# A change to a kernel

A Trainium2 kernel in Tile. Each change is traced through the code before it is run; then its result is given, and at the end why.

## The inputs

From the reference program:

~~~python
D_MODEL = 1024
BATCH = 1
SEQ = 1024
DEPTH = 2
CHUNK = 64
Q_BLOCK = 128
N_EVEN = (DEPTH + 1) // 2
N_ODD = DEPTH // 2
MLA_HEADS = 8
MLA_Q_LORA = 384
MLA_KV_LORA = 256
MLA_NOPE = 64
MLA_ROPE = 32
MLA_V = 64
SB_HEADS = 8
SB_HEAD_DIM = 64
SB_W = SB_HEADS * SB_HEAD_DIM
AB_WIDTH = MLA_HEADS * MLA_V + SB_W
AB_IN = MLA_Q_LORA + MLA_KV_LORA + MLA_ROPE + 3 * SB_W + AB_WIDTH
DIFF_HEADS = 8
DIFF_HEAD_DIM = 64
DIFF_QK = DIFF_HEADS * 2 * DIFF_HEAD_DIM
DIFF_WIDTH = DIFF_HEADS * 2 * DIFF_HEAD_DIM
DIFF_IN = 2 * DIFF_QK + 2 * DIFF_WIDTH
REL_BUCKETS = 32
REL_MAX_DIST = 128
ROPE_THETA = 10000.0
NORM_EPS = 1e-6
SUBLN_EPS = 1e-5
NEG_INF = -1e30
kernel_name = 'hybrid_mla_stickbreak_diffattn_encoder'
_drawn_inputs = setup_inputs
def setup_inputs(seed: int = 0) -> dict:
    key = jax.random.key(seed)
    ks = jax.random.split(key, 24)
    nrm = lambda k, shape, s: jax.random.normal(k, shape, jnp.float32) * s
    D = D_MODEL
    return {
        'x': nrm(ks[0], (BATCH, SEQ, D), 1.0),
        'c': nrm(ks[1], (BATCH, D), 1.0),
        'pos_offset': (jax.random.randint(ks[2], (BATCH,), 0, 64) * CHUNK).astype(jnp.int32),
        'rel_bias_table': nrm(ks[3], (REL_BUCKETS, DIFF_HEADS), 0.5),
        'ada_w': nrm(ks[4], (DEPTH, D, 3 * D), D ** -0.5),
        'ada_b': nrm(ks[5], (DEPTH, 3 * D), 0.01),
        'norm_g': 1.0 + nrm(ks[6], (DEPTH, D), 0.01),
        'final_g': 1.0 + nrm(ks[7], (D,), 0.01),
        'ab_w_in': nrm(ks[8], (N_EVEN, D, AB_IN), D ** -0.5),
        'ab_q_norm_g': 1.0 + nrm(ks[9], (N_EVEN, MLA_Q_LORA), 0.01),
        'ab_kv_norm_g': 1.0 + nrm(ks[10], (N_EVEN, MLA_KV_LORA), 0.01),
        'ab_w_uq': nrm(ks[11], (N_EVEN, MLA_Q_LORA, MLA_HEADS * (MLA_NOPE + MLA_ROPE)), MLA_Q_LORA ** -0.5),
        'ab_w_ukv': nrm(ks[12], (N_EVEN, MLA_KV_LORA, MLA_HEADS * (MLA_NOPE + MLA_V)), MLA_KV_LORA ** -0.5),
        'ab_w_out': nrm(ks[13], (N_EVEN, AB_WIDTH, D), AB_WIDTH ** -0.5),
        'dif_w_in': nrm(ks[14], (N_ODD, D, DIFF_IN), D ** -0.5),
        'dif_lam_q1': nrm(ks[15], (N_ODD, DIFF_HEAD_DIM), 0.1),
        'dif_lam_k1': nrm(ks[16], (N_ODD, DIFF_HEAD_DIM), 0.1),
        'dif_lam_q2': nrm(ks[17], (N_ODD, DIFF_HEAD_DIM), 0.1),
        'dif_lam_k2': nrm(ks[18], (N_ODD, DIFF_HEAD_DIM), 0.1),
        'dif_subln_g': 1.0 + nrm(ks[19], (N_ODD, 2 * DIFF_HEAD_DIM), 0.01),
        'dif_w_out': nrm(ks[20], (N_ODD, DIFF_WIDTH, D), DIFF_WIDTH ** -0.5),
    }
def setup_inputs(seed=0):
    import zlib
    import numpy as np
    out = dict(_drawn_inputs(seed))
    spreads = {}
    factors = {'ada_b': 4.59,
     'norm_g': 8.0,
     'final_g': 34.347,
     'ab_q_norm_g': 8.0,
     'ab_kv_norm_g': 8.0,
     'dif_lam_q1': 4.693,
     'dif_lam_k1': 6.304,
     'dif_lam_q2': 4.985,
     'dif_lam_k2': 8.0,
     'dif_subln_g': 64.0,
     'rel_bias_table': 3.043}
    for name, (base, spread) in spreads.items():
        noise = np.random.default_rng([zlib.crc32(name.encode()), seed]).standard_normal(out[name].shape)
        drawn = base * np.exp(spread * noise) if base else spread * noise
        out[name] = __import__('jax').numpy.asarray(drawn.astype(out[name].dtype))
    for name, factor in factors.items():
        out[name] = (out[name] * factor).astype(out[name].dtype)
    return out
~~~

## The kernel

This version passes the check below. Parts that the changes do not touch are left out, as marked.

~~~python
import math
from contextlib import ExitStack
import numpy as np
import concourse.bass as bass
import concourse.tile as tile
from concourse import mybir
from concourse.masks import make_identity
from concourse._compat import with_exitstack
F32 = mybir.dt.float32
F32R = mybir.dt.float32r
BF16 = mybir.dt.bfloat16
I32 = mybir.dt.int32
AF = mybir.ActivationFunctionType
ALU = mybir.AluOpType
AX = mybir.AxisListType
PSUM = bass.MemoryType.PSUM
DRAM = bass.MemoryType.DRAM
P = 128
D = 1024
S = 1024
KC = D // P
NT = S // P
NB_AB = 22
NEG = -1e30
ORDER = (4, 0, 5, 1, 6, 2, 7, 3)
ORDER_SEQ = (0, 1, 4, 2, 3, 5, 6, 7)
LAM_INIT = 0.8 - 0.6 * math.exp(-0.3)
NREL = 1152
NZB = 4
VB0 = 2
EH = "pool"
EL = "pool"
N_FILL = (3, 3, 2, 3, 2, 3, 4, 4)
QB1 = 3
N_AHEAD = ((0, "vs", 1), (1, "zt", 2), (2, "w_st", 2), (3, "w_st", 2))
SC = "aava"
WLO = ("vec", "vec", "vec", "pool", "pool")
PT1 = 3
MFT = (2, 3)
ZB1 = 2
INV_FREQ = (
# ... lines 42 to 46 left out
BUCKET_STARTS = (
# ... lines 48 to 52 left out
def _two_pi_parts():
    rest = 2.0 * math.pi
    parts = []
    for _ in range(3):
        m, e = math.frexp(rest)
        part = math.ldexp(math.floor(m * 1024.0) / 1024.0, e)
        parts.append(part)
        rest -= part
    parts.append(rest)
    return parts
@with_exitstack
def kernel_body(ctx, tc, a, out):
    nc = tc.nc
    mm = nc.tensor.matmul
    def dma(dst, src):
        dst = dst.bitcast(F32) if dst.dtype == F32R else dst
        src = src.bitcast(F32) if src.dtype == F32R else src
        return nc.sync.dma_start(dst, src)
    const = ctx.enter_context(tc.tile_pool(name="const", bufs=1))
    wpool = ctx.enter_context(tc.tile_pool(name="wpool", bufs=2))
    rpool = ctx.enter_context(tc.tile_pool(name="rpool", bufs=16))
    dram = ctx.enter_context(tc.tile_pool(name="dram", bufs=1, space=DRAM))
    ps_s = ctx.enter_context(tc.tile_pool(name="ps_s", bufs=3, space=PSUM))
    ps_t = ctx.enter_context(tc.tile_pool(name="ps_t", bufs=2, space=PSUM))
    ps_v = ctx.enter_context(tc.tile_pool(name="ps_v", bufs=1, space=PSUM))
    ps_d = ctx.enter_context(tc.tile_pool(name="ps_d", bufs=2, space=PSUM))
    def res(name, dt=F32R):
        return rpool.tile([P, S], dt, name=name, tag="res")
    def s_bank():
        return ps_s.tile([P, 512], F32, name="sc", tag="sc")
    def t_bank():
        return ps_t.tile([P, 512], F32, name="tr", tag="tr")
    def v_bank():
        return ps_v.tile([P, 512], F32, name="pv", tag="pv")
    def d_bank():
        return ps_d.tile([P, 512], F32, name="psd", tag="psd")
    zs_d = dram.tile([4, P, S], F32, name="zs_d")
    yh_d = [dram.tile([8, P, S], F32, name=f"yh{i}_d") for i in range(2)]
    yl_d = [dram.tile([8, P, S], F32, name=f"yl{i}_d") for i in range(2)]
    cqh_d = dram.tile([3, P, S], F32, name="cqh_d")
    cql_d = dram.tile([3, P, S], F32, name="cql_d")
    ckh_d = dram.tile([2, P, S], F32, name="ckh_d")
    ckl_d = dram.tile([2, P, S], F32, name="ckl_d")
    tq_d = dram.tile([2, P, S], F32, name="tq_d")
    rq_d = dram.tile([NT, P], F32, name="rq_d")
    rkv_d = dram.tile([NT, P], F32, name="rkv_d")
    krot_d = dram.tile([P, S], F32, name="krot_d")
    xp_d = dram.tile([S, D], F32, name="xp_d")
    x1_d = dram.tile([S, D], F32, name="x1_d")
    rel_r = dram.tile([8, NREL], F32, name="rel_r")
    rel_d = dram.tile([8, 24, NREL], F32, name="rel_d")
    rin_d = dram.tile([8, NT, P], F32, name="rin_d")
    rst_d = dram.tile([8, NT, P], F32, name="rst_d")
    gate_d = dram.tile([2, D], F32, name="gate_d")
    smalls = const.tile([P, 82], F32, name="smalls")
# ... lines 108 to 110 left out
    identf = const.tile([P, P], F32, name="identf")
    make_identity(nc, identf)
    identb = const.tile([P, P], BF16, name="identb")
    make_identity(nc, identb)
    ones_sq = const.tile([P, P], F32, name="ones_sq")
    nc.gpsimd.memset(ones_sq, 1.0)
    ones = ones_sq[:, 0:1]
    mask_sb = const.tile([P, P], BF16, name="mask_sb")
# ... lines 119 to 121 left out
    mask_ch = const.tile([P, P], BF16, name="mask_ch")
    nc.gpsimd.memset(mask_ch, 0.0)
    nc.gpsimd.memset(mask_ch[0:64, 64:128], NEG)
    modc = [const.tile([P, 16], F32, name=f"modc{i}") for i in range(2)]
    gsc = [const.tile([P, 8], F32, name=f"gsc{i}") for i in range(2)]
    c_act = const.tile([P, 8], F32, name="c_act")
    neglam = const.tile([P, 1], F32, name="neglam")
    subgl = const.tile([P, 1], F32, name="subgl")
    def sub(eng, out_, x_, y_):
        return (nc.vector if eng == "vec" else nc.gpsimd).tensor_tensor(out_, x_, y_, op=ALU.subtract)
    def split(hi, lo, src, eng_hi="act", eng_lo="vec"):
        if eng_hi == "act":
            nc.scalar.copy(hi, src)
        else:
            (nc.vector if eng_hi == "vec" else nc.gpsimd).tensor_copy(hi, src)
        return sub(eng_lo, lo, src, hi.bitcast(F32))
    def wprep(src, n=1024, eng_hi="act", eng_lo="pool", alloc=None):
        st = wpool.tile([P, 1024], F32, name="w_st", tag="w_st")
        dma(st[:, :n], src)
        alloc = alloc or (lambda name: wpool.tile([P, 1024], F32R, name=name, tag=name))
        hi, lo = alloc("w_hi"), alloc("w_lo")
        split(hi[:, :n], lo[:, :n], st[:, :n], eng_hi, eng_lo)
        return hi[:, :n], lo[:, :n]
    def mm3(ps, sh, sl, mh, ml, start, stop):
        mm(ps, sh, mh, start=start, stop=False)
        mm(ps, sh, ml, start=False, stop=False)
        mm(ps, sl, mh, start=False, stop=stop)
    def dense_fm(w, rhs, evac, bank=None):
        wh, wl = (t.rearrange("p (k c) -> p k c", c=P) for t in w)
        nk = len(rhs)
        for half in range(2):
            ps = (bank or d_bank)()
            sl = slice(half * 512, half * 512 + 512)
            for k in range(nk):
                mm3(ps, wh[:, k, :], wl[:, k, :], rhs[k][0][:, sl], rhs[k][1][:, sl], k == 0, k == nk - 1)
            evac(ps, half, sl)
    def rstd_cols(pool, ss, n, scale, eps, name, extra=None, bufs=2):
        h, r, t = (pool.tile([P, n], F32, name=name + x, tag=name + x, bufs=bufs) for x in "hrt")
        if extra is None:
            nc.vector.tensor_scalar(h, ss, scale, eps, op0=ALU.mult, op1=ALU.add)
        else:
            nc.vector.scalar_tensor_tensor(t, extra, eps, extra, op0=ALU.mult, op1=ALU.mult)
            nc.vector.scalar_tensor_tensor(h, ss, scale, t, op0=ALU.mult, op1=ALU.add)
        ri = r.bitcast(I32)
        nc.vector.tensor_scalar(ri, h.bitcast(I32), 1, None, op0=ALU.logical_shift_right)
        nc.vector.tensor_scalar(ri, ri, -1, 0x5F3759DF, op0=ALU.mult, op1=ALU.add)
        nc.vector.tensor_scalar(h, h, -0.5, None, op0=ALU.mult)
        for _ in range(3):
            nc.vector.tensor_mul(t, r, r)
            nc.vector.tensor_mul(t, t, h)
            nc.vector.scalar_tensor_tensor(r, t, 1.5, r, op0=ALU.add, op1=ALU.mult)
        return r
    def row_out(pool, cols, n, dst, bank):
        tr = bank()
        nc.tensor.transpose(tr[0:n, 0:P], cols, identf)
        row = pool.tile([16, P], F32, name="row", tag="row", bufs=2)
        nc.vector.tensor_copy(row[0:n], tr[0:n, 0:P])
        dma(dst, row[0:n])
    def row_bc(src, n):
        o = src.rearrange("(o t) p -> o (t p)", o=1)
        if src.shape[0] == NT:
            return o.to_broadcast([n, S])
        return o.rearrange("o (b x) -> o b x", b=2).to_broadcast([n, 2, 256])
    def cols_bc(dg, cols, bank):
        ps = bank()
        for n in range(4):
            sl = slice(n * P, n * P + P)
            nc.vector.tensor_scalar(dg[:, sl], identf, cols[:, n:n + 1], None, op0=ALU.mult)
            mm(ps[:, sl], ones_sq, dg[:, sl], start=True, stop=True)
        return ps
    def row_sums(tile_of, nt, bank):
        ps = bank()
        for t in range(nt):
            mm(ps[:, t:t + 1], tile_of(t), ones, start=True, stop=True)
        return ps[:, 0:nt]
    def modulate(pool, hT, layer, k, sl, src, eng_hi, eng_lo, tag="hf", bufs=3):
        hf = pool.tile([P, 512], F32, name="hf", tag=tag, bufs=bufs)
        nc.scalar.activation(hf, src, AF.Identity, scale=gsc[layer][:, k:k + 1], bias=modc[layer][:, k:k + 1])
        return split(hT[k][0][:, sl], hT[k][1][:, sl], hf, eng_hi, eng_lo)
    def mod_finish(layer):
        nc.vector.tensor_scalar(gsc[layer], modc[layer][:, 8:16], 1.0, None, op0=ALU.add)
        nc.vector.tensor_mul(gsc[layer], gsc[layer], ng[:, layer * 8:layer * 8 + 8])
    def z_evac(z, func, scale):
        def evac(ps, half, sl):
            nc.scalar.activation(z[:, sl], ps, func, scale=scale)
            if func == AF.Sigmoid:
                nc.vector.tensor_mul(z[:, sl], z[:, sl], ps)
            else:
                nc.vector.scalar_tensor_tensor(z[:, sl], z[:, sl], 1.0, ps, op0=ALU.add, op1=ALU.mult)
        return evac
    def v_evac(vs, scale=None):
        def evac(ps, half, sl):
            if scale is None:
                nc.scalar.copy(vs[:, sl], ps)
            else:
                nc.vector.tensor_mul(vs[:, sl], ps, scale[:, sl])
        return evac
    def v_rows(vs, hi, lo, n):
        for g in range(2):
            tr = t_bank()
            for j in range(4):
                nc.tensor.transpose(tr[:, j * P:(j + 1) * P], vs[:, (4 * g + j) * P:(4 * g + j + 1) * P], identf)
            src = tr.rearrange("p (t e d) -> p t e d", t=4, e=n)
            nc.scalar.copy(hi(g), src)
            sub("vec", lo(g), src, hi(g).bitcast(F32))
    def v_pair(vs, vt):
        v_rows(vs, lambda g: vt[:, 4 * g:4 * g + 4, 0::3, :], lambda g: vt[:, 4 * g:4 * g + 4, 1:3, :], 2)
    def pieces(i):
        L = P * (i + 1)
        if i < 4:
            return [(0, L, max(256, L))]
        return [(0, 512, 512), (512, L - 512, max(256, L - 512))]
    def scores(i, pairs, mask):
        q = slice(i * P, i * P + P)
        got = []
        for lo_, n, nn in pieces(i):
            ps = s_bank()
            diag = mask is not None and lo_ <= i * P < lo_ + n
            for m, (st, mv) in enumerate(pairs):
                mm(ps[:, :nn], st[:, q], mv[:, lo_:lo_ + nn], start=m == 0, stop=not diag and m == len(pairs) - 1)
            if diag:
                mm(ps[:, i * P - lo_:i * P - lo_ + P], identb, mask, start=False, stop=True)
            got.append((ps[:, :n], slice(lo_, lo_ + n)))
        return got
    def transpose_chunk(c, pa, pb):
        tiles = []
        for j in range(c + 1):
# ... lines 249 to 255 left out
            th = pools["pt"].tile([P, 512], F32R, name="pt_h", tag="pt_h")
            tl = pools["pt"].tile([P, 512], F32R, name="pt_l", tag="pt_l")
# ... lines 258 to 262 left out
        return tiles
    def pv_chunk(dst, tiles, passes):
        n = len(tiles)
        for j, tt in enumerate(tiles):
            for m in range(2):
                kb = 2 * j + 1 - m
                ps_ = passes(kb)
                for x, (st, w) in enumerate(ps_):
                    mm(dst, st, tt[w][:, m * 256:m * 256 + 256],
                       start=j == 0 and m == 0 and x == 0,
                       stop=j == n - 1 and m == 1 and x == len(ps_) - 1)
# ... lines 274 to 291 left out
    def w_tile(i):
        if i < 4:
            return pools["pw"].tile([P, 512], F32, name="f0", tag="f0", bufs=2)
        return pools["pw"].tile([P, 1024], F32, name="g0", tag="g0", bufs=3)
    def u_tile(i):
        if i < 4:
            return pools["pu"].tile([P, 514], F32, name="f1", tag="f1", bufs=2)
        return pools["pu"].tile([P, 1026], F32, name="g1", tag="g1", bufs=2)
    def qk_dense(w, hT, b_t, bank=None):
        a_t = pools["qk"].tile([P, S], F32R, name="qk_a", tag="qk_a")
        k_t = pools["qk"].tile([P, S], F32R, name="qk_k", tag="qk_k")
        def evac(ps, half, sl):
            split(a_t[:, sl], k_t[:, sl], ps, "act", "vec")
        dense_fm(w, hT, evac, bank)
        dma(b_t[0:64], k_t[0:64])
        dma(k_t[0:64], a_t[64:128])
        dma(a_t[64:128], a_t[0:64])
        return a_t, b_t, k_t
    def zero_lo(n, pool):
        ts = [pool.tile([P, S], F32R, name=f"qk_b{j}", tag=f"qk_b{j}", bufs=1) for j in range(n)]
        for t_ in ts:
            nc.gpsimd.memset(t_[64:128].bitcast(F32), 0.0)
        return ts
    def half_passes(vt, e):
        st = lambda kb: vt[:, kb, 2 * e:2 * e + 2, :].rearrange("p s d -> p (s d)")
        return lambda kb: [(st(kb), 0), (st(kb), 1)]
    def par_view(ap, par, seq=False):
        if seq:
            return halves(ap[:, 512 * par:512 * par + 512])
        return ap.rearrange("p (b c x) -> p c b x", b=2, c=2)[:, par]
    def halves(ap):
        return ap.rearrange("p (b x) -> p b x", b=2)
    def col(i, seq=False):
        return i if seq else (i // 2) % 2 * 4 + i // 4 * 2 + i % 2
    def put_y(layer, blk, par, y, keep, pool, tag_h, tag_l, bufs):
        if keep is not None:
            split(halves(keep[par][0]), halves(keep[par][1]), y, "act", "vec")
            return
        yh = pool.tile([P, 512], F32R, name="yh", tag=tag_h, bufs=bufs)
        yl = pool.tile([P, 512], F32R, name="yl", tag=tag_l, bufs=bufs)
        split(halves(yh), halves(yl), y, "act", "pool")
        dma(par_view(yh_d[layer][blk], par), halves(yh))
        dma(par_view(yl_d[layer][blk], par), halves(yl))
    def keep_y():
        return [(pools["qk"].tile([P, S], F32R, name="y_h", tag="qk_a")[:, :512],
                 pools["qk"].tile([P, S], F32R, name="y_l", tag="qk_k")[:, :512]) for _ in range(2)]
    def finish_half(pool, pv, par, e, ot, seq=False):
        mine = slice(0, 64) if e == 0 else slice(64, 128)
        other = slice(64, 128) if e == 0 else slice(0, 64)
        cp = pool.tile([P, 512], F32, name="cp", tag="cp", bufs=1)
        nc.scalar.copy(cp[mine], pv[other])
        nc.vector.tensor_tensor(par_view(ot, par, seq)[mine], halves(pv)[mine], halves(cp)[mine], op=ALU.add)
    def load_wo(layer, half, f2s, alloc, gate, eng):
        wo = {}
        for f2 in f2s:
            st = wpool.tile([P, 1024], F32, name="w_st", tag="w_st")
# ... lines 348 to 357 left out
    def load_y(layer, t, f0, n, pool=None):
        yt = []
        for src, nm in ((yh_d[layer], "hi"), (yl_d[layer], "lo")):
            if pool is None:
                y_ = wpool.tile([P, 1024], F32R, name="w_" + nm, tag="w_" + nm)
            else:
                y_ = pool.tile([P, 4 * P], F32R, name="y_" + nm, tag="y_" + nm, bufs=2)
            y_ = y_.rearrange("p (f c) -> p f c", c=P)[:, :n, :]
            dma(y_, src[f0:f0 + n, :, t * P:t * P + P].rearrange("f p c -> p f c"))
            yt.append(y_)
        return {f0 + j: (yt[0][:, j, :], yt[1][:, j, :]) for j in range(n)}
    def rows_of(y2, t, f, seq=False):
        o = col(t, seq) % 4 * P
        return {f: tuple(y_[:, o:o + P] for y_ in y2[col(t, seq) // 4])}
    def cycle_bank():
        cyc[0] += 1
        return (s_bank, s_bank, s_bank, d_bank, d_bank)[cyc[0] % 5]()
    def out_half(ys, wo, fs, x_, xr, bank):
        ps = bank()
        for n, f in enumerate(fs):
            mm3(ps, ys[f][0], ys[f][1], wo[f][0], wo[f][1], n == 0, n == len(fs) - 1)
        nc.vector.tensor_tensor(x_, ps, xr, op=ALU.add)
    def load_gate(pool, layer, half, tag="gate", bufs=1):
        g = pool.tile([P, 512], F32, name="gate", tag=tag, bufs=bufs)
        dma(g, gate_d[layer:layer + 1, half * 512:half * 512 + 512].to_broadcast([P, 512]))
        return g
    pools = {}
    cyc = [0]
    FIN_BANK = (t_bank, s_bank)
    NLD = 6
    hT = [(res(f"h0h{k}"), res(f"h0l{k}")) for k in range(KC)]
    with tc.tile_pool(name="a0", bufs=1, reuse_waits="tile") as a0:
        sgc = a0.tile([P, 8], F32, name="sgc")
        nc.scalar.activation(sgc, c_sb, AF.Sigmoid)
        nc.vector.tensor_mul(c_act, c_sb, sgc)
        cb = a0.tile([P, D], F32, name="cb", tag="cs")
        dma(cb, a["c"].to_broadcast([P, D]))
        csg = a0.tile([P, D], F32, name="csg", tag="junkd")
# ... lines 396 to 398 left out
        def ada_load(k):
            ada_st[k] = a0.tile([P, 2, D], F32, name="ada_st", tag="ld", bufs=NLD)
            return dma(ada_st[k].rearrange("p i d -> p (i d)"), a["ada_t"][k - 1] if k else a["ada_0"])
        def wide(name, tag):
            return a0.tile([P, S], F32, name=name, tag=tag, bufs=4)
        def x_load(g):
            ts = []
            for t in range(4 * g, 4 * g + 4):
                xt = wide("xt", "ab"[g])
                dma(xt, a["x"][t * P:t * P + P, :])
                ts.append(xt)
            return ts
        def x_norm(xts):
            ss = a0.tile([P, 4], F32, name="ss", tag="ss", bufs=2)
            for j, xt in enumerate(xts):
                junk = a0.tile([P, D], F32, name="junk", tag="junk")
                nc.scalar.activation(junk, xt, AF.Square, accum_out=ss[:, j:j + 1])
            rs = rstd_cols(a0, ss, 4, 1.0 / D, 1e-6, "rc")
            for j, xt in enumerate(xts):
                if SC[j] == "a":
                    nc.scalar.activation(xt, xt, AF.Copy, scale=rs[:, j:j + 1])
                else:
                    last = nc.vector.tensor_scalar(xt, xt, rs[:, j:j + 1], None, op0=ALU.mult)
            return last
        def dots(st):
            m = a0.tile([P, 2], F32, name="adm", tag="adm", bufs=4)
            for n in range(2):
                junk = a0.tile([P, D], F32, name="junkd", tag="junkd")
                nc.vector.tensor_tensor_reduce(junk, st[:, n, :], cb, op0=ALU.mult, op1=ALU.add, scale=1.0, scalar=0.0,
                                               accum_out=m[:, n:n + 1])
            return m
        def ada_block(k):
            m = dots(ada_st[k]) if k else a0_ps
            nc.vector.tensor_tensor(modc[0][:, k::8], m, adab[:, k:16:8], op=ALU.add)
            return nc.vector.scalar_tensor_tensor(gsc[0][:, k:k + 1], modc[0][:, 8 + k:9 + k], 1.0, ng[:, k:k + 1],
                                                  op0=ALU.add, op1=ALU.mult)
        def x_mod(g, k, xts, lo):
            tr = t_bank()
            for j in range(4):
                nc.tensor.transpose(tr[:, j * P:(j + 1) * P], xts[j][:, k * P:(k + 1) * P], identf)
            hf = a0.tile([P, 512], F32, name="hf", tag="hf", bufs=3)
            sl = slice(g * 512, g * 512 + 512)
            nc.scalar.activation(hf, tr, AF.Identity, scale=gsc[0][:, k:k + 1], bias=modc[0][:, k:k + 1])
            hi = nc.scalar.copy(hT[k][0][:, sl], hf)
            return sub(lo, hT[k][1][:, sl], hf, hT[k][0][:, sl].bitcast(F32)), hi
        in_a0 = lambda tag, bufs: (lambda t_: (lambda name: t_[:, 0 if name == "w_hi" else 1, :]))(
            a0.tile([P, 2, 1024], F32R, name="wl", tag=tag, bufs=bufs))
        wl = []
        def w_load(b):
            alloc = (lambda name: wpool.tile([P, 1024], F32R, name=name, tag=name)) if b < 2 else \
                in_a0("acc", 1) if b == 2 else in_a0("ld", NLD)
            hi, lo = alloc("w_hi"), alloc("w_lo")
            st = wpool.tile([P, 1024], F32, name="w_st", tag="w_st") if b < 2 else wide("wst", "b")
            dma(st, a["w0"][16 + b])
            split(hi, lo, st, "act", WLO[b])
            wl.append(tuple(t_.rearrange("p (k c) -> p k c", c=P) for t_ in (hi, lo)))
        x0 = x_load(0)
        ada_load(0)
        a0_ps = v_bank()[:, 0:2]
        st0 = ada_st[0].rearrange("p i d -> p (i d)").rearrange("p (k i c) -> p k i c", i=2, c=P)
        for n in range(2):
            for k in range(KC):
                mm(a0_ps[:, n:n + 1], st0[:, k, n, :], c_act[:, k:k + 1], start=k == 0, stop=k == KC - 1)
        normed = x_norm(x0)
        with tc.issue_after(normed.ins):
            known = ada_block(0)
            x_mod(0, 0, x0, "vec")
            with tc.issue_after(known.ins):
                for b in (0, 1):
                    w_load(b)
                ada_load(1)
                for b in (2, 3):
                    w_load(b)
                ada_load(2)
                w_load(4)
        loaded = ada_load(3)
        with tc.issue_after(loaded.ins):
            x1 = x_load(1)
        fb = [s_bank(), s_bank(), s_bank(), d_bank(), d_bank()]
        for k in range(KC):
            if k + 1 < KC:
                known = ada_block(k + 1)
                _, done = x_mod(0, k + 1, x0, "vec")
                if k + 4 < KC:
                    held = ada_load(k + 4)
            if k == 2:
                with tc.issue_after(known.ins), tc.issue_after(done.ins):
                    x_norm(x1)
            for b in range(5):
                mm3(fb[b], wl[b][0][:, k, :], wl[b][1][:, k, :], hT[k][0][:, :512], hT[k][1][:, :512], k == 0, k == KC - 1)
        sqt = {}
        def latent_evac(b, half, ps):
            sl = slice(half * 512, half * 512 + 512)
            if b % 2 == 0:
                sqt[half, b // 2] = wide("lsq", "ab"[half])
            gain, hi_d, lo_d, j = (qg, cqh_d, cql_d, b) if b < 3 else (kvg, ckh_d, ckl_d, b - 3)
            nc.scalar.activation(sqt[half, b // 2][:, b % 2 * 512:b % 2 * 512 + 512], ps, AF.Square)
            lh = a0.tile([P, 512], F32R, name="lat_h", tag="lat_h", bufs=2)
            ll = a0.tile([P, 512], F32R, name="lat_l", tag="lat_l", bufs=2)
            nc.scalar.activation(lh, ps, AF.Copy, scale=gain[:, j:j + 1])
            nc.vector.scalar_tensor_tensor(ll, ps, gain[:, j:j + 1], lh.bitcast(F32), op0=ALU.mult, op1=ALU.subtract)
            dma(hi_d[j][:, sl], lh)
            return dma(lo_d[j][:, sl], ll)
        for k in range(KC):
            ready, _ = x_mod(1, k, x1, "vec")
        for b in range(5):
            latent_evac(b, 0, fb[b])
        for b in range(5):
            ps = (s_bank, d_bank)[b % 2]()
            for k in range(KC):
                mm3(ps, wl[b][0][:, k, :], wl[b][1][:, k, :], hT[k][0][:, 512:], hT[k][1][:, 512:], k == 0, k == KC - 1)
            latent_evac(b, 1, ps)
        with tc.issue_after(ready.ins):
            pos_i = a0.tile([P, 1], I32, name="pos_i")
            dma(pos_i, a["pos"].to_broadcast([P, 1]))
            pos_f = a0.tile([P, 1], F32, name="pos_f")
            nc.vector.tensor_copy(pos_f, pos_i)
            ar = a0.tile([P, S], F32, name="ar", tag="ld", bufs=NLD)
            dma(ar, a["arange"].to_broadcast([P, S]))
            cs = a0.tile([P, S], F32, name="cs", tag="cs")
            nred = a0.tile([P, S], F32, name="nred", tag="junkd")
            nc.vector.tensor_scalar(ar, ar, pos_f, cst[:, 0:1], op0=ALU.add, op1=ALU.mult)
            nc.vector.tensor_scalar(nred, ar, 1.0 / (2.0 * math.pi), cst[:, 1:2], op0=ALU.mult, op1=ALU.add)
            nc.vector.tensor_scalar(nred, nred, 12582912.0, None, op0=ALU.add)
            nc.vector.tensor_scalar(nred, nred, -12582912.0, None, op0=ALU.add)
            for part in _two_pi_parts():
                nc.vector.scalar_tensor_tensor(ar, nred, -part, ar, op0=ALU.mult, op1=ALU.add)
            nc.vector.tensor_scalar(ar, ar, cst[:, 2:3], 3.1415925, op0=ALU.add, op1=ALU.min)
            nc.vector.tensor_scalar(ar, ar, -3.1415925, None, op0=ALU.max)
            nc.scalar.activation(cs, ar, AF.Sin, scale=cst[:, 3:4])
            lamt = a0.tile([P, 4, 64], F32, name="lamt", tag="ld", bufs=NLD)
            dma(lamt.rearrange("p n d -> p (n d)"), a["lam"].to_broadcast([P, 256]))
            lj = a0.tile([P, 2, 64], F32, name="lj")
            nc.vector.tensor_mul(lj, lamt[:, 0::2, :], lamt[:, 1::2, :])
            le = a0.tile([P, 2], F32, name="le")
            nc.vector.reduce_sum(le, lj, axis=AX.X)
            nc.scalar.activation(le, le, AF.Exp)
            nc.vector.tensor_tensor(neglam, le[:, 1:2], le[:, 0:1], op=ALU.subtract)
            nc.vector.tensor_scalar(neglam, neglam, -LAM_INIT, None, op0=ALU.add)
            nc.vector.tensor_scalar(subgl, subg, 0.5 * (1.0 - LAM_INIT), None, op0=ALU.mult)
        tab = a0.tile([32, 8], F32, name="tab")
        dma(tab, a["tab"])
        rows = a0.tile([8, NREL], F32, name="rows", tag="junk")
        for s3 in range(3):
            cl = slice(s3 * 384, s3 * 384 + 384)
            oh = a0.tile([32, 512], F32, name="oh", tag="hf", bufs=3)
            dma(oh[:, :384], a["onehot"][:, cl])
            ps = t_bank()
            mm(ps[0:8, :384], tab, oh[:, :384], start=True, stop=True)
            nc.scalar.mul(rows[:, cl], ps[0:8, :384], 8.0)
        dma(rel_r, rows)
        gt = a0.tile([P, 16], F32, name="gt")
        def ada_rest():
            bias = adab.rearrange("p (i n) -> p i n", n=8)
            for n in range(2):
                dst, b_ = ((gt, bias[:, 2::3, :]), (modc[1], bias[:, 3:5, :]))[n]
                dst = dst.rearrange("p (i n) -> p i n", n=8)
                for k in range(KC):
                    st = a0.tile([P, 2, D], F32, name="ada_st", tag="ld", bufs=NLD)
                    dma(st.rearrange("p i d -> p (i d)"), a["ada_r"][n, k])
                    nc.vector.tensor_tensor(dst[:, :, k], dots(st), b_[:, :, k], op=ALU.add)
                    yield k
        rest = ada_rest()
        def more(n):
            with tc.issue_after(ready.ins):
                for _ in range(n):
                    next(rest, None)
        def latent_norm(b0, n, row_d):
            part = lambda half, b: sqt[half, b // 2][:, b % 2 * 512:b % 2 * 512 + 512]
            for half in range(2):
                for b in range(b0 + 1, b0 + n):
                    nc.gpsimd.tensor_tensor(part(half, b0), part(half, b0), part(half, b), op=ALU.add)
            ss = row_sums(lambda t: part(t // 4, b0)[:, t % 4 * P:t % 4 * P + P], NT, v_bank)
            r = rstd_cols(a0, ss, NT, 1.0 / (n * P), 1e-6, "rl")
            row_out(a0, r, NT, row_d, v_bank)
        krt = wide("krt", "b")
        def kr_evac(ps, half, sl):
            nc.vector.tensor_mul(krt[:, sl], ps, cs[:, sl])
        latent_norm(0, 3, rq_d)
        latent_norm(3, 2, rkv_d)
        rqb = wide("rqb", "b")
        dma(rqb, row_bc(rq_d, P))
        more(3)
        te = wide("te", "a")
        nc.vector.tensor_copy(te[0:64], rqb[0:64])
        nc.vector.tensor_mul(te[64:128], rqb[64:128], cs[64:128])
        dma(tq_d[0], te)
        to = wide("to", "a")
        nc.vector.tensor_mul(to[0:64], rqb[0:64], cs[0:64])
        nc.vector.tensor_copy(to[64:128], rqb[64:128])
        dma(tq_d[1], to)
        with tc.issue_after(held.ins):
            wkr = wprep(a["w0"][21])
        dense_fm(wkr, hT, kr_evac, s_bank)
        more(2)
        krc = wide("krc", "b")
        for qd in range(4):
            o = qd ^ 1
            nc.scalar.copy(krc[32 * qd:32 * qd + 32], krt[32 * o:32 * o + 32])
        nc.gpsimd.tensor_tensor(krt, krt, krc, op=ALU.add)
        dma(krot_d, krt)
        more(2)
        for h in range(8):
            dma(rel_d[h], rel_r[h:h + 1, :].to_broadcast([24, NREL]))
        for b in range(NZB):
            z = wide("zb", "a")
            with tc.issue_after(held.ins):
                wz = wprep(a["w0"][8 + 4 + b])
            dense_fm(wz, hT, z_evac(z, AF.Sigmoid, 1.0), s_bank)
            dma(zs_d[b], z)
            more(4)
        more(16)
        row_out(a0, gt, 16, gate_d.rearrange("i (n p) -> (i n) p", p=P), t_bank)
        mod_finish(1)
    at0 = ExitStack()
    enter = lambda st, name, bufs, side="left": st.enter_context(
        tc.tile_pool(name=name, bufs=bufs, side=side, reuse_waits="tile"))
    pools["qk"] = enter(at0, "qk0", 2, "right")
    qkp = pools["qk"]
    atb = ExitStack()
    pools["pw"] = enter(atb, "pw0", 2)
    pools["pt"] = enter(atb, "pt0", 3)
    yp = enter(atb, "yp0", 2)
    mp = enter(atb, "mp", 1)
    sbp = ExitStack()
    pools["pu"] = enter(sbp, "pu0", 2)
    zp = enter(sbp, "zp0", 2)
    def v_tiles():
        vs = yp.tile([P, S], F32, name="vs", tag="vs", bufs=1)
        vt = yp.tile([P, NT, 4, 64], F32R, name="vt", tag="vt", bufs=VB0)
        return vs, vt
    qb = zero_lo(2, zp)
    for pr in range(4):
        ot = yp.tile([P, S], F32, name="ot", tag="ot", bufs=1)
        vs, vt = v_tiles()
        qk = [qk_dense(wprep(a["w0"][2 * pr]), hT, qb[0])]
        dense_fm(wprep(a["wv0"][pr]), hT, v_evac(vs))
        v_pair(vs, vt)
        zt = zp.tile([P, S], F32, name="zt", tag="zt")
        for e in range(2):
            a_t, b_t, k_t = qk[e]
            def sb_weights(i):
                L = P * (i + 1)
                u, w = u_tile(i), w_tile(i)
                nc.gpsimd.memset(u[:, L:L + 1], 1.0)
                for ps, sl in scores(i, [(a_t, k_t), (b_t, k_t)], mask_sb):
                    nc.scalar.activation(u[:, sl], ps, AF.Sigmoid, scale=-0.125)
                    nc.scalar.activation(w[:, sl], ps, AF.Sigmoid, scale=0.125)
                ur = u[:, 0:L][:, ::-1]
                nc.vector.tensor_tensor_scan(ur, ur, ur, 1.0, op0=ALU.mult, op1=ALU.bypass)
                nc.vector.tensor_mul(w[:, :L], w[:, :L], u[:, 1:L + 1])
                return w
            run_heads(sb_weights, half_passes(vt, e), lambda pv, par: finish_half(yp, pv, par, e, ot))
            if e == 0:
                qk.append(qk_dense(wprep(a["w0"][2 * pr + 1]), hT, qb[1]))
                dense_fm(wprep(a["w0"][8 + pr]), hT, z_evac(zt, AF.Sigmoid, 1.0))
        if pr < 4 - NZB:
            zm = zp.tile([P, S], F32, name="zt", tag="zt")
            dense_fm(wprep(a["w0"][12 + NZB + pr]), hT, z_evac(zm, AF.Sigmoid, 1.0))
            dma(zs_d[NZB + pr], zm)
        nc.gpsimd.tensor_mul(ot, ot, zt)
        for par in range(2):
            put_y(0, 4 + pr, par, par_view(ot, par), None, yp, "yh", "yl", 1)
    sbp.close()
    mla = ExitStack()
    wop = enter(at0, "wop", 4, "right")
    mf = enter(mla, "mf", 1)
    mscale = 96.0 ** -0.5
    ck, cq = [], []
    for b in range(2):
        ck.append((res(f"ckh{b}"), res(f"ckl{b}")))
        dma(ck[b][0], ckh_d[b])
        dma(ck[b][1], ckl_d[b])
    rkv = mp.tile([P, S], F32, name="rkv", tag="rkv")
    dma(rkv, row_bc(rkv_d, P))
    for b in range(3):
        cq.append((res(f"cqh{b}"), res(f"cql{b}")))
        dma(cq[b][0], cqh_d[b])
        dma(cq[b][1], cql_d[b])
    tq = [res(f"tqt{e}", F32) for e in range(2)]
    for e in range(2):
        dma(tq[e], tq_d[e])
    kst = [(res(f"ksh{e}"), res(f"ksl{e}")) for e in range(2)]
    rr = (slice(64, 128), slice(0, 64))
    nr = (slice(0, 64), slice(64, 128))
    for half in range(2):
        sl = slice(half * 512, half * 512 + 512)
        kr_t = mp.tile([P, 512], F32, name="kr_t", tag="mq_f", bufs=2)
        dma(kr_t, krot_d[:, sl])
        for e in range(2):
            split(kst[e][0][rr[e], sl], kst[e][1][rr[e], sl], kr_t[rr[e]], "act", "pool")
    wo_alloc = lambda n: wop.tile([P, S], F32R, name=n, tag="wo")
    def rows_part(half, wo, fs, src):
        sl = slice(half * 512, half * 512 + 512)
        for t in range(NT):
            ys = load_y(0, t, fs[0], len(fs), mf)
            xr = mf.tile([P, 512], F32, name="xr", tag="xr", bufs=2)
            dma(xr, src[t * P:t * P + P, sl])
            out_half(ys, wo, fs, xr, xr, d_bank)
            dma(xp_d[t * P:t * P + P, sl], xr)
            yield
    def fill():
        for half in range(2):
            yield from rows_part(half, load_wo(0, half, (2, 3), wo_alloc, load_gate(mf, 0, half, "xr", 2), nc.gpsimd), (4, 5, 6, 7), a["x"])
        yield from rows_part(0, wo_a, (0, 1, 2), xp_d)
    filler = fill()
    y_last = None
    def mla_prep(h):
        pr, e = divmod(h, 2)
        qh_ = qkp.tile([P, S], F32R, name="mq_h", tag="qk_a")
        ql_ = qkp.tile([P, S], F32R, name="mq_l", tag="qk_k")
        def q_evac(ps, half, sl):
            qt = mp.tile([P, 512], F32, name="mq_f", tag="mq_f", bufs=2)
            nc.vector.tensor_mul(qt, ps, tq[e][:, sl])
            split(qh_[:, sl], ql_[:, sl], qt, "act", "pool")
        def kn_evac(ps, half, sl):
            knp = mp.tile([P, 512], F32, name="kn_f", tag="mq_f", bufs=2)
            nc.vector.tensor_mul(knp, ps, rkv[:, sl])
            for e_ in range(2):
                split(kst[e_][0][nr[e_], sl], kst[e_][1][nr[e_], sl], knp[nr[e_]], "act", "pool")
        if e == 0:
            pair["wq"] = wprep(a["wuq"][pr], 768, EH, EL)
        dense_fm([w[:, e * 384:e * 384 + 384] for w in pair["wq"]], cq, q_evac)
        if e == 0:
            pair["ot"] = yp.tile([P, S], F32, name="ot", tag="ot", bufs=1)
            vs, pair["vt"] = v_tiles()
            wkv = wprep(a["wukv"][pr], 512, EH, EL)
            dense_fm([w[:, 0:256] for w in wkv], ck, v_evac(vs, rkv))
            dense_fm([w[:, 256:512] for w in wkv], ck, kn_evac)
            v_pair(vs, pair["vt"])
            pair["zt"] = mf.tile([P, S], F32, name="zt", tag="zt", bufs=1)
# ... lines 730 to 733 left out
    for h in range(8):
# ... lines 735 to 743 left out
        lst = mp.tile([P, NT], F32, name="lst", tag="lst", bufs=2)
        lst2 = mp.tile([P, 4], F32, name="lst2", tag="lst2", bufs=2)
        def mla_weights(i):
            w = w_tile(i)
            st = mp.tile([P, 3], F32, name="st", tag="st", bufs=4)
# ... lines 749 to 761 left out
        def mla_mid(par):
            c1 = slice(4 * par, 4 * par + 4)
            rl = mp.tile([P, 4], F32, name="rl", tag="rl", bufs=2)
            if not seq:
                nc.vector.tensor_tensor(lst[:, 4 * par + 2:4 * par + 4], lst[:, 4 * par + 2:4 * par + 4],
                                        lst2[:, 2 * par:2 * par + 2], op=ALU.add)
            elif par == 1:
                nc.vector.tensor_tensor(lst[:, 4:8], lst[:, 4:8], lst2, op=ALU.add)
            nc.vector.reciprocal(rl, lst[:, c1])
            row_out(mp, rl, 4, rin_d[h, c1], t_bank)
            rb = mp.tile([P, 512], F32, name="rb", tag="rb", bufs=1)
# ... lines 773 to 775 left out
        def mla_done(pv, par):
            finish_half(yp, pv, par, e, ot, seq)
            if e == 1:
                z_, o_ = par_view(zt, par, seq), par_view(ot, par, seq)
                nc.vector.tensor_tensor(o_, o_, z_, op=ALU.mult)
                put_y(0, pr, par, o_, y_last, yp, "yh", "yl", 1)
# ... lines 782 to 784 left out
        for _ in range(N_FILL[h]):
            next(filler)
    next(filler, None)
    wo_b = load_wo(0, 1, (0, 1), wo_alloc, load_gate(mf, 0, 1, "xr", 2), nc.gpsimd)
    hT = [(res(f"h1h{k}"), res(f"h1l{k}")) for k in range(KC)]
    xs = {}
    ssq = [mp.tile([P, 4], F32, name=f"ss{g}") for g in range(2)]
    def e_load(t):
        ys = load_y(0, t, 0, 3, mf if t % 4 in MFT else None)
        ys.update(rows_of(y_last, t, 3, True))
        return ys
    def e_left(t, bank):
        sl = slice(0, 512)
        out_half(rows_of(y_last, t, 3, True), wo_a, (3,), xs[t][:, sl], xs[t][:, sl], bank)
    def e_right(t, ys, bank):
        sl = slice(512, 1024)
        out_half(ys, wo_b, (0, 1, 2, 3), xs[t][:, sl], xs[t][:, sl], bank)
    def e_square(t, junk):
        dma(x1_d[t * P:t * P + P, :], xs[t])
        nc.scalar.activation(junk, xs[t], AF.Square, accum_out=ssq[t // 4][:, t % 4:t % 4 + 1])
    def e_norm(pool, ts):
        g, j = divmod(ts[0], 4)
        n = len(ts)
        rs = rstd_cols(pool, ssq[g][:, j:j + n], n, 1.0 / D, 1e-6, f"rd{n}", bufs=1)
        for t in ts:
            r = rs[:, t - ts[0]:t - ts[0] + 1]
            if t % 2:
                nc.scalar.activation(xs[t], xs[t], AF.Copy, scale=r)
            else:
                nc.vector.tensor_scalar(xs[t], xs[t], r, None, op0=ALU.mult)
    def e_mod(g, ks, bank, *hf):
        for k in ks:
            tr = bank()
            for j in range(4):
                nc.tensor.transpose(tr[:, j * P:(j + 1) * P], xs[4 * g + j][:, k * P:(k + 1) * P], identf)
            modulate(hf[0], hT, 1, k, slice(g * 512, g * 512 + 512), tr, "vec", "pool" if k % 2 else "vec", *hf[1:])
    xs[0] = yp.tile([P, D], F32, name="x1_0", tag="vs", bufs=1)
    xv = yp.tile([P, 2, D], F32, name="x1_v", tag="vt", bufs=VB0)
    xs[1], xs[2] = xv[:, 0, :], xv[:, 1, :]
    xs[3] = mp.tile([P, D], F32, name="x1_3", tag="rkv")
    junk = wpool.tile([P, 1024], F32, name="junk", tag="w_st")
# ... lines 826 to 834 left out
    with tc.tile_pool(name="c0", bufs=1, reuse_waits="tile") as c0:
        junk = c0.tile([P, D], F32, name="junk")
        e_norm(c0, range(4))
        for t in range(4, 8):
            xs[t] = c0.tile([P, D], F32, name=f"x1_{t}")
            dma(xs[t], xp_d[t * P:t * P + P, :])
            e_right(t, ys[t], s_bank)
        for t in range(4, 8):
            e_left(t, s_bank)
            e_square(t, junk)
        e_mod(0, range(KC), d_bank, c0)
# ... lines 846 to 859 left out
    for h in range(8):
        bank = s_bank if h == 0 else d_bank
        comps = []
        for c in range(2):
            comps.append(qk_dense(wprep(a["w1"][2 * h + c]), hT, qb[nq % QB1], bank))
            nq += 1
            if c == 0:
                vs = yp.tile([P, S], F32, name="vs", tag="vs")
                dense_fm(wprep(a["wv1"][h]), hT, v_evac(vs), bank)
                zt = yp.tile([P, S], F32, name="zt", tag="zt", bufs=ZB1)
                dense_fm(wprep(a["w1"][16 + h]), hT, z_evac(zt, AF.Tanh, 0.5), bank)
        v_t = yp.tile([P, NT, 2, 128], F32R, name="v_t", tag="v_t")
        v_rows(vs, lambda g: v_t[:, 4 * g:4 * g + 4, 0:1, :], lambda g: v_t[:, 4 * g:4 * g + 4, 1:2, :], 1)
        tz = yp.tile([P, S], F32, name="tz", tag="tz")
        rel = rel_d[h]
        dma(tz, bass.AP(tensor=rel.tensor, offset=rel.offset + 127, ap=[[NREL - 16, 8], [NREL - 1, 16], [1, S]]))
        nc.gpsimd.memset(tz[0:64, 960:1024], NEG)
        lst = yp.tile([P, NT], F32, name="lst", tag="lst", bufs=2)
        lst2 = yp.tile([P, 4], F32, name="lst2", tag="lst2", bufs=2)
        fin = []
        seq = h == 7
        def diff_weights(i):
            L = P * (i + 1)
            c1 = col(i, seq)
            st = yp.tile([P, 10], F32, name="st", tag="st", bufs=4)
            es = (u_tile(i), w_tile(i))
            for c in range(2):
# ... lines 887 to 889 left out
                for n, (ps, sl) in enumerate(got):
                    nc.vector.tensor_tensor_reduce(e_[:, sl], ps, tz[:, S - L + sl.start:S - L + sl.stop], op0=ALU.add,
                                                   op1=ALU.max, scale=1.0, scalar=-3e38, accum_out=st[:, n:n + 1])
                if i < 4:
# ... lines 894 to 899 left out
            nc.vector.scalar_tensor_tensor(st[:, 6:7], st[:, 5:6], neglam, lst[:, c1:c1 + 1], op0=ALU.mult,
                                           op1=ALU.mult)
            nc.vector.scalar_tensor_tensor(es[1][:, :L], es[1][:, :L], st[:, 6:7], es[0][:, :L], op0=ALU.mult, op1=ALU.add)
            return es[1]
        rb = yp.tile([P, S], F32, name="rb", tag="rb")
# ... lines 905 to 922 left out
        def diff_done(pv, par):
            ov = yp.tile([P, 512], F32, name="ov", tag="ov", bufs=2)
            nc.scalar.copy(ov, pv)
            sq = yp.tile([P, 512], F32, name="sq", tag="sq", bufs=2)
# ... lines 927 to 940 left out
    for pair_ in (N_AHEAD[0:2], N_AHEAD[2:4]):
        ys = {}
        for t, tag, bufs in pair_:
            ys[t] = load_y(1, t, 0, 6)
            ahead[t] = (wpool if tag == "w_st" else yp).tile([P, D], F32, name="xa", tag=tag, bufs=bufs)
# ... lines 946 to 951 left out
    with tc.tile_pool(name="e0", bufs=1, reuse_waits="tile") as e0:
        fg = e0.tile([P, D], F32, name="fg")
        dma(fg, a["final_g"].to_broadcast([P, D]))
        for t in range(NT):
            if t in ahead:
                xr, f0 = ahead[t], 6
            else:
                f0 = 0
                xr = e0.tile([P, D], F32, name="xr", tag="xr", bufs=4)
# ... lines 961 to 963 left out
            xn = e0.tile([P, D], F32, name="xn", tag="xn", bufs=3)
            ss = e0.tile([P, 2], F32, name="ss", tag="ss", bufs=2)
            junk = e0.tile([P, D], F32, name="junk", tag="junk", bufs=1)
# ... lines 967 to 970 left out
            s1 = e0.tile([P, 1], F32, name="s1", tag="s1", bufs=2)
            nc.vector.tensor_tensor(s1, ss[:, 0:1], ss[:, 1:2], op=ALU.add)
            r = rstd_cols(e0, s1, 1, 1.0 / D, 1e-6, "rg")
            for half in range(2):
# ... lines 975 to 978 left out
def _layout(inputs):
    f = {k: np.asarray(v) for k, v in inputs.items()}
    def blk(w):
        k = w.shape[0] // P
        return w.reshape(k, P, w.shape[1]).transpose(1, 0, 2).reshape(P, -1)
    def wo_blk(w):
        return w.reshape(4, 2, P, 2, 512).transpose(3, 0, 2, 1, 4).reshape(2, 4, P, 1024)
    def cols(v):
        return v.reshape(-1, P).T
    def rows(w):
        return w.transpose(2, 3, 1, 0).reshape(8, P, 2 * D)
# ... lines 990 to 995 left out
    blocks += [np.concatenate([kr, sw(kr), kr, sw(kr)], axis=1)]
    w0 = np.stack([blk(b) for b in blocks])
    wv0 = np.stack([blk(vs[:, b * P:b * P + P]) for b in range(4)])
    uq = f["ab_w_uq"][0].reshape(384, 8, 96)
# ... lines 1000 to 1018 left out
    for (s, b), (e, _) in zip(starts[:-1], starts[1:]):
        onehot[b, s + 1023:e + 1023] = 1.0
    cst = np.zeros((P, 4), np.float32)
    for p in range(P):
        is_cos = (p // 32) % 2 == 0
        cst[p] = (INV_FREQ[p % 16], 0.25 if is_cos else 0.0, math.pi / 2 if is_cos else 0.0,
                  1.0 if is_cos or p % 32 >= 16 else -1.0)
    arrays = {
        "x": f["x"][0], "pos": f["pos_offset"].reshape(1, 1), "tab": f["rel_bias_table"],
        "c": f["c"].reshape(1, D),
        "ada_0": blk(f["ada_w"][0, :, :2 * D].reshape(D, 2, 8, P)[:, :, 0].reshape(D, 2 * P)),
        "ada_t": rows(f["ada_w"][0, :, :2 * D].reshape(D, 2, 8, P))[1:],
        "ada_r": np.stack([rows(f["ada_w"][:, :, 2 * D:].transpose(1, 0, 2).reshape(D, 2, 8, P)),
                           rows(f["ada_w"][1, :, :2 * D].reshape(D, 2, 8, P))]),
        "ada_b": f["ada_b"], "final_g": f["final_g"].reshape(1, D),
        "smalls": np.concatenate([cols(f["c"][0]), cst, cols(f["ada_b"][0]), cols(f["ada_b"][1]), cols(f["norm_g"][0]),
                                  cols(f["norm_g"][1]), cols(f["ab_q_norm_g"][0]), cols(f["ab_kv_norm_g"][0]),
                                  cols(f["dif_subln_g"][0])], axis=1),
        "w0": w0, "wv0": wv0, "wuq": wuq, "wukv": wukv, "wo0": wo_blk(f["ab_w_out"][0]),
        "w1": np.stack(b1), "wv1": np.stack([blk(v[:, P * i:P * i + P]) for i in range(8)]),
        "wo1": wo_blk(f["dif_w_out"][0]),
# ... lines 1040 to 1043 left out
def kernel(**inputs):
# ... lines 1045 to 1049 left out
    for name, arr in arrays.items():
        aps[name] = nc.dram_tensor(f"in_{name}_dram", arr.shape, mybir.dt.from_np(arr.dtype), kind="ExternalInput").ap()
    out = nc.dram_tensor("out_0_dram", (S, D), F32, kind="ExternalOutput").ap()
    with tile.TileContext(nc, schedule_with_timeline_sim=True) as tc:
        kernel_body(tc, aps, out)
    r = run_bass_kernel_spmd(nc, [{f"in_{n}_dram": arr for n, arr in arrays.items()}], core_ids=[0])
    return np.asarray(r.results[0]["out_0_dram"]).reshape(1, S, D)
~~~

## The check

Each version is built for the chip and then run in the instruction-level simulator with its race detector on. The run must end, and the outputs must be finite and agree with the reference within bounds. A version can fail by a data race, a semaphore race, a deadlock, NaN or inf, wrong values, a read of memory that it has not written, or a refusal by the build. The simulator fills memory that was never written with NaN and refuses most reads of bytes that still belong to an earlier tile. Tile gives a tile its slot at its first write; tiles of one tag take their slots in the order in which the code first writes them, while other ready work may be reordered; a deadlock over slots is found when the kernel is built.

## Change 1, to the kernel above

~~~diff
--- before.py
+++ after.py
@@ -515,7 +515,7 @@
             nc.vector.tensor_copy(pos_f, pos_i)
             ar = a0.tile([P, S], F32, name="ar", tag="ld", bufs=NLD)
             dma(ar, a["arange"].to_broadcast([P, S]))
-            cs = a0.tile([P, S], F32, name="cs", tag="cs")
+            cs = wide("cs", "b")
             nred = a0.tile([P, S], F32, name="nred", tag="junkd")
             nc.vector.tensor_scalar(ar, ar, pos_f, cst[:, 0:1], op0=ALU.add, op1=ALU.mult)
             nc.vector.tensor_scalar(nred, ar, 1.0 / (2.0 * math.pi), cst[:, 1:2], op0=ALU.mult, op1=ALU.add)
@@ -555,14 +555,15 @@
                 dst = dst.rearrange("p (i n) -> p i n", n=8)
                 for k in range(KC):
                     st = a0.tile([P, 2, D], F32, name="ada_st", tag="ld", bufs=NLD)
-                    dma(st.rearrange("p i d -> p (i d)"), a["ada_r"][n, k])
-                    nc.vector.tensor_tensor(dst[:, :, k], dots(st), b_[:, :, k], op=ALU.add)
+                    with tc.issue_after((turned if n or k > 1 else held).ins):
+                        dma(st.rearrange("p i d -> p (i d)"), a["ada_r"][n, k])
+                    with tc.issue_after(turned.ins):
+                        nc.vector.tensor_tensor(dst[:, :, k], dots(st), b_[:, :, k], op=ALU.add)
                     yield k
         rest = ada_rest()
         def more(n):
-            with tc.issue_after(ready.ins):
-                for _ in range(n):
-                    next(rest, None)
+            for _ in range(n):
+                next(rest, None)
         def latent_norm(b0, n, row_d):
             part = lambda half, b: sqt[half, b // 2][:, b % 2 * 512:b % 2 * 512 + 512]
             for half in range(2):
@@ -571,14 +572,16 @@
             ss = row_sums(lambda t: part(t // 4, b0)[:, t % 4 * P:t % 4 * P + P], NT, v_bank)
             r = rstd_cols(a0, ss, NT, 1.0 / (n * P), 1e-6, "rl")
             row_out(a0, r, NT, row_d, v_bank)
-        krt = wide("krt", "b")
+        krt = wide("krt", "a")
         def kr_evac(ps, half, sl):
             nc.vector.tensor_mul(krt[:, sl], ps, cs[:, sl])
+        with tc.issue_after(held.ins):
+            wkr = wprep(a["w0"][21])
+        dense_fm(wkr, hT, kr_evac, s_bank)
         latent_norm(0, 3, rq_d)
         latent_norm(3, 2, rkv_d)
         rqb = wide("rqb", "b")
         dma(rqb, row_bc(rq_d, P))
-        more(3)
         te = wide("te", "a")
         nc.vector.tensor_copy(te[0:64], rqb[0:64])
         nc.vector.tensor_mul(te[64:128], rqb[64:128], cs[64:128])
@@ -587,17 +590,13 @@
         nc.vector.tensor_mul(to[0:64], rqb[0:64], cs[0:64])
         nc.vector.tensor_copy(to[64:128], rqb[64:128])
         dma(tq_d[1], to)
-        with tc.issue_after(held.ins):
-            wkr = wprep(a["w0"][21])
-        dense_fm(wkr, hT, kr_evac, s_bank)
-        more(2)
         krc = wide("krc", "b")
         for qd in range(4):
             o = qd ^ 1
             nc.scalar.copy(krc[32 * qd:32 * qd + 32], krt[32 * o:32 * o + 32])
         nc.gpsimd.tensor_tensor(krt, krt, krc, op=ALU.add)
-        dma(krot_d, krt)
-        more(2)
+        turned = dma(krot_d, krt)
+        more(4)
         for h in range(8):
             dma(rel_d[h], rel_r[h:h + 1, :].to_broadcast([24, NREL]))
         for b in range(NZB):
~~~

### Trace

**Step 1. The diff in order.**
- Hunk 1: `cs` goes from tag "cs" (one slot, shared with `cb`) to `wide("cs", "b")`, tag "b", 4 slots, same [128, 1024] F32 shape.
- Hunk 2: `ada_rest` puts each load behind `held` (n=0, k=0 or 1) or `turned` (all others), and wraps the dots in `issue_after(turned.ins)`. `more` loses its `issue_after(ready.ins)`.
- Hunk 3: `krt` goes from tag "b" to tag "a". The `wkr` load and `dense_fm` move ahead of both `latent_norm` calls. `more(3)` goes.
- Hunk 4: the old `wkr` block and two `more(2)` go. `turned` names the store to `krot_d`, and `more(4)` follows it.

**Step 2. Does tag "b" have room for `cs`?** First writes in code order: `wst` for w_load 2, 3, 4; four `xt` of `x_load(1)`; three `lsq` of half 1 (b = 0, 2, 4); `cs`; `rqb`; `krc`. The three `lsq` and `cs` take the four slots that the `xt` tiles give up. The `xt` tiles are last read by the transposes of `x_mod(1, 7, x1, ...)`, which need neither `cs` nor any latent result. `cs` must be first written after `lsq` for b=4, whose matmuls need `wl[4]` and `hT`, not `cs`. `rqb` needs a slot from an `lsq`. `sqt[1,0]` is last read in `latent_norm(0, 3)`, and that call feeds `rq_d`, which `rqb` loads, so the slot is already on its way. `krc` needs one more, given by `sqt[1,1]` or `sqt[1,2]` after `latent_norm(3, 2)`. That call does not read `krc`. Tag "b" has no cycle.

**Step 3. Does tag "a" have room for `krt`?** Order: four `xt` of `x_load(0)`; three `lsq` of half 0; `krt`; `te`; `to`; four `zb`. Three `lsq` and `krt` fill four slots. Is `krt` blocked by something behind it? Its first write is `nc.vector.tensor_mul(krt[:, sl], ps, cs[:, sl])`, which needs `wkr`, `hT` and `cs`; none needs `te` or `rqb`. `te` and `to` take slots of half-0 `lsq` tiles, released by the latent norms. The `zb` tiles take the remaining slot, then those released by the stores to `tq_d`, `krot_d` and `zs_d`. This closes on the reads listed.

**Step 4. What became of `cb`, the old holder of tag "cs"?** `dots` reads `cb` at `nc.vector.tensor_tensor_reduce(junk, st[:, n, :], cb, ...)`, including in `ada_rest`. In the former code `cs` could take that single slot only after all 16 later dots had finished with `cb`. If `cs` were still there, a dot that waits for `turned` would close a ring: `turned` needs `krt`, `krt` needs `cs`, `cs` needs `cb` released, and `cb` needs the dots. Hunk 1 removes the link: no later tile bears tag "cs", so `cb` stays live until the dots are done. The ring is open at `cs = wide("cs", "b")`.

**Step 5. Are `turned` and `held` bound when the generator uses them?** `rest = ada_rest()` only makes the generator. Its body first runs at `next(rest, None)`. The first call of `more` is `more(4)`, directly after `turned = dma(krot_d, krt)`, so the name is bound. `held` was last set at k=3 by `ada_load(7)`. Each `with` block ends before `yield k`, so no ordering context leaks outside the generator.

**Step 6. What do the ordering edges bind?** `issue_after` adds edges only for instructions on the named instruction's engine. `turned` is a sync DMA. The loads under it are bound: n=0, k=2 and later follow the `krot_d` store on that queue. The vector dots under `issue_after(turned.ins)` receive no edge; the block does nothing to them. Do the dots need it? Each reads `st`, `cb` and `adab` and writes `junkd`, `adm` and `dst`. The data dependency on the load of `st` orders them, and Tile emits that wait. A dot for k=0 or 1 may run before `turned`, which is harmless: `gt` and `modc[1]` are not inputs of the `krt` chain. Losing the `ready` edge removes a preference, since the dots read nothing that `ready` produces.

**Step 7. Tags "ld" and "junkd".** "ld" order, six slots: ada 0, ada 1, `wl[3]`, ada 2, `wl[4]`, ada 3 to 7, `ar`, `lamt`, then 16 `st`. `wl[3]` and `wl[4]` stay until the half-1 matmuls. The other four slots carry the ada tiles, released by `dots(ada_st[k])`, or by matmuls for k=0. `ar` now may stay until `cs` gets its "b" slot, which step 2 ties only to half-1 work. That work needs no further "ld" slot. The first two `st` loads may issue after `held`; their slots come from ada tiles, `ar` or `lamt`, none of which waits on them. "junkd": `nred` precedes every `junkd` of `ada_rest`, as the code writes them, and is last read by the reduction chain on `ar`, before the Sin. No cycle there.

**Step 8. Does the sync queue lock behind a later load?** The k=2 load sits behind `turned`; `turned` needs `krt` after `nc.gpsimd.tensor_tensor(krt, krt, krc, op=ALU.add)`. That needs `krc`, the latent norms' slots and the `wkr` load. The `rq_d`, `rkv_d`, `rqb` and `wkr` DMAs carry no edge to `turned`. The later `rel_d` and `wz` loads do not feed it.

**Step 9. The moved dense.** `wprep` takes `w_st`, `w_hi`, `w_lo` slots of `wpool`, two each. `w_hi` and `w_lo` come from `wl[0]`, free after its half-1 matmuls; `dense_fm` then uses two `s_bank` tiles, released by earlier latent evacuations. `latent_norm` uses `v_bank` alone, so the exchange of order changes no PSUM tag's sequence: the two `s_bank` tiles still follow half 1 and still precede the `zb` blocks. Both halves of `hT` are complete in data terms, since Tile tracks those writes.

**Step 10. Who writes each byte before its first read?** `cs` is written whole by the Sin activation, before `kr_evac`, `te` and `to` in code order. Both `kr_evac` halves fill `krt`, 512 columns each. `krc` is filled by four 32-partition copies. The vector multiply reads one PSUM tensor and one SBUF tensor starting at partition 0, which the Trainium skill's limit of one PSUM input allows. The precedence of `krot_d`'s store over its later loads comes from Tile's tracking.

**Step 11. Are all 16 `ada_rest` trips drawn?** `more(4)` gives n=0, k=0 to 3. Four `more(4)` in the z loop give n=0, k=4 to 7; n=1, k=0 to 3; n=1, k=4 to 7; then none. `more(16)` finds the generator exhausted, and `next(rest, None)` accepts that. So `gt` and `modc[1]` are full before `row_out(a0, gt, ...)` and `mod_finish(1)`.

**Step 12. Space.** `cb` keeps tag "cs", and "a" and "b" already exist with tiles of this size. No tag grows.

**Step 13. Weighing.** No fault was found. `run_heads` and the other omitted bodies do not touch `cs`, `krt` or `krc`. The riskiest new access is `cs` in tag "b" while `cb` lives on; it closes because the `xt` slots come free without `cs`, and because `rqb` and `krc` reuse `lsq` slots that the latent norms release. The vector edge that has no effect costs only timing. The forecast is a pass, with the remaining risk in slot scheduling.

Verdict before the run: it passes the check (chance of passing: 89 in 100).

### Result

The version passed the check. It also gave the right result on a Trainium2 chip.

## Why change 1 passed

A near version deadlocked:

~~~text
DeadlockException: Deadlock detected!
Tile cs_815 (needed by I-827, InstActivation from kernel.py::528) is waiting for a slot of tag 'cs' (without tag= or offset=, a tile's tag is its name) of pool 'a0' (bufs=1); all of that tag's slots are held by cb_149.
Tile ckh0_4541 (needed by I-4543, InstDMACopy from kernel.py::70) is waiting for a slot of tag 'res' of pool 'rpool' (bufs=16); all of that tag's slots are held by h0h0_127, h0h1_129, h0h2_131, h0h3_133, h0h4_135, h0h5_137, h0h6_139, h0h7_141, h0l0_128, h0l1_130, h0l2_132, h0l3_134, h0l4_136, h0l5_138, h0l6_140, h0l7_142.
[cut]
~~~

From that version to this one:

~~~diff
--- before.py
+++ after.py
@@ -516,5 +516,5 @@
             ar = a0.tile([P, S], F32, name="ar", tag="ld", bufs=NLD)
             dma(ar, a["arange"].to_broadcast([P, S]))
-            cs = a0.tile([P, S], F32, name="cs", tag="cs")
+            cs = wide("cs", "b")
             nred = a0.tile([P, S], F32, name="nred", tag="junkd")
             nc.vector.tensor_scalar(ar, ar, pos_f, cst[:, 0:1], op0=ALU.add, op1=ALU.mult)
@@ -556,12 +556,13 @@
                 for k in range(KC):
                     st = a0.tile([P, 2, D], F32, name="ada_st", tag="ld", bufs=NLD)
-                    dma(st.rearrange("p i d -> p (i d)"), a["ada_r"][n, k])
-                    nc.vector.tensor_tensor(dst[:, :, k], dots(st), b_[:, :, k], op=ALU.add)
+                    with tc.issue_after((turned if n or k > 1 else held).ins):
+                        dma(st.rearrange("p i d -> p (i d)"), a["ada_r"][n, k])
+                    with tc.issue_after(turned.ins):
+                        nc.vector.tensor_tensor(dst[:, :, k], dots(st), b_[:, :, k], op=ALU.add)
                     yield k
         rest = ada_rest()
         def more(n):
-            with tc.issue_after(turned.ins):
-                for _ in range(n):
-                    next(rest, None)
+            for _ in range(n):
+                next(rest, None)
         def latent_norm(b0, n, row_d):
             part = lambda half, b: sqt[half, b // 2][:, b % 2 * 512:b % 2 * 512 + 512]
@@ -572,5 +573,5 @@
             r = rstd_cols(a0, ss, NT, 1.0 / (n * P), 1e-6, "rl")
             row_out(a0, r, NT, row_d, v_bank)
-        krt = wide("krt", "b")
+        krt = wide("krt", "a")
         def kr_evac(ps, half, sl):
             nc.vector.tensor_mul(krt[:, sl], ps, cs[:, sl])
~~~

The place most easily broken is the loop between the sync-queue edge and the `cs` slot. `issue_after` on `turned`, a sync DMA, adds edges to the `ada_r` loads in `ada_rest`. `turned = dma(krot_d, krt)` needs `krt`, which `kr_evac` forms from `cs`. `cb` is read by every `dots`, so it stays live until all 16 later loads have arrived.

In the near version `cs` had tag "cs" with `bufs=1`, the slot of `cb`, and `more` placed every later load behind `turned`. The message names that wait: "Tile cs_815 ... is waiting for a slot of tag 'cs' ... held by cb_149", needed by an activation, by the code likely the Sin. The ring is cs, cb, dots, loads, `turned`, `krt`, cs. The ckh0_4541 wait on the `hT` tiles is likely a consequence, since later work never starts.

`cs = wide("cs", "b")` opens the ring: its slot comes from the `xt` tiles, which need neither `cs` nor `turned`. Freeing only the loads for n=0, k=0 and 1 would leave 14 loads behind `turned` and the ring closed (not run). The rule is from the code and message: `bufs=1` gives one slot, and its holder must be released first.

The trace in hindsight. The forecast was right. Step 4 decided it: it named the ring through `cs`, `cb`, the dots and `turned`, and the near version's message shows its slot wait. Step 6 supplies how the dots wait: only through their loads, because `turned` is on the sync queue. The counts hold on recount: three `lsq` and `cs` in four "b" slots, and 16 trips from `more(4)` five times, the last finding none. The remark in step 13 that `run_heads` and other omitted bodies do not touch `cs`, `krt` or `krc` rests on left-out lines. The pass settles the slot doubts of steps 2, 3 and 7, and the chip run agrees on the result.

To carry over. When loads are ordered behind a DMA, follow what that DMA needs back to each tile that still has to take the slot of a one-slot tag, and check that the tile holding that slot is not read by work that needs those loads.
